# A change to a kernel

A Trainium2 kernel in raw Bass. Each change is traced through the code before it is run; then its result is given, and at the end why.

## The inputs

From the reference program:

~~~python
D_MODEL = 1024
BATCH = 1
SEQ = 1024
DEPTH = 2
GRID_W = 64
CTX_LEN = 256
N_MOD = 6
EPS = 1e-6
ROPE_BASE = 10000.0
QBLK = 128
NEG_INF = -1e30
A_HEADS = 12
A_NOPE = 64
A_ROPE = 32
A_QK = A_NOPE + A_ROPE
A_V = 64
A_Q_LORA = 256
A_KV_LORA = 128
A_IN = A_Q_LORA + A_KV_LORA + A_ROPE
B_GROUPS = 4
B_GDIM = 64
B_WIDTH = B_GROUPS * B_GDIM
EVEN_IN = A_IN + B_WIDTH
EVEN_MIX = A_HEADS * A_V + B_WIDTH
C_HEADS = 12
C_KV_HEADS = 4
C_GROUP = C_HEADS // C_KV_HEADS
C_HDIM = 64
C_WINDOW = 128
C_QW = C_HEADS * C_HDIM
C_KW = C_KV_HEADS * C_HDIM
D_GROUPS = 4
D_GDIM = 64
D_WIDTH = D_GROUPS * D_GDIM
D_WINDOWS = (2, 4, 8, 16)
ODD_IN = C_QW + 2 * C_KW + D_WIDTH
ODD_MIX = C_QW + D_WIDTH
D_FF = 2816
CONV_W = 3
N_EVEN = (DEPTH + 1) // 2
N_ODD = DEPTH // 2
kernel_name = 'hybrid_mla_fnet_swa_pool_dit'
_drawn_inputs = setup_inputs
def setup_inputs(seed: int = 0) -> dict:
    key = jax.random.key(seed)
    ks = iter(jax.random.split(key, 32))
    D = D_MODEL
    def nrm(shape, scale):
        return jax.random.normal(next(ks), shape, jnp.float32) * scale
    def gain(shape):
        return 1.0 + nrm(shape, 0.02)
    return {
        'x': nrm((BATCH, SEQ, D), 1.0),
        'c': nrm((BATCH, D), 1.0),
        'ctx': nrm((BATCH, CTX_LEN, D), 1.0),
        'c_ctx': nrm((D,), 1.0),
        'mod_w': nrm((DEPTH, D, N_MOD * D), 0.5 * D ** -0.5),
        'mod_b': nrm((DEPTH, N_MOD * D), 0.01),
        'norm1_g': gain((DEPTH, D)),
        'norm2_g': gain((DEPTH, D)),
        'mla_w_in': nrm((N_EVEN, D, EVEN_IN), D ** -0.5),
        'mla_cq_g': gain((N_EVEN, A_Q_LORA)),
        'mla_ckv_g': gain((N_EVEN, A_KV_LORA)),
        'mla_w_uq': nrm((N_EVEN, A_Q_LORA, A_HEADS * A_QK), A_Q_LORA ** -0.5),
        'mla_w_ukv': nrm((N_EVEN, A_KV_LORA, A_HEADS * (A_NOPE + A_V)), A_KV_LORA ** -0.5),
        'mla_q_g': gain((N_EVEN, A_QK)),
        'mla_k_g': gain((N_EVEN, A_QK)),
        'fnet_w': nrm((N_EVEN, B_GROUPS, B_GDIM, B_GDIM), B_GDIM ** -0.5),
        'even_w_out': nrm((N_EVEN, EVEN_MIX, D), EVEN_MIX ** -0.5),
        'win_w_in': nrm((N_ODD, D, ODD_IN), D ** -0.5),
        'win_q_g': gain((N_ODD, C_HDIM)),
        'win_k_g': gain((N_ODD, C_HDIM)),
        'win_sink': nrm((N_ODD, C_KV_HEADS, C_GROUP), 0.5),
        'pool_w': nrm((N_ODD, D_GROUPS, D_GDIM, D_GDIM), D_GDIM ** -0.5),
        'pool_scale': 0.5 + nrm((N_ODD, D_WIDTH), 0.1),
        'odd_w_out': nrm((N_ODD, ODD_MIX, D), ODD_MIX ** -0.5),
        'ffn_up': nrm((DEPTH, D, 2 * D_FF), D ** -0.5),
        'ffn_conv_w': nrm((DEPTH, CONV_W, 2 * D_FF), CONV_W ** -0.5),
        'ffn_conv_b': nrm((DEPTH, 2 * D_FF), 0.01),
        'ffn_down': nrm((DEPTH, D_FF, D), D_FF ** -0.5),
    }
def setup_inputs(seed=0):
    import zlib
    import numpy as np
    out = dict(_drawn_inputs(seed))
    spreads = {}
    factors = {'ctx': 3.727,
     'mod_b': 4.363,
     'norm1_g': 8.0,
     'norm2_g': 6.51,
     'mla_cq_g': 8.0,
     'mla_ckv_g': 8.0,
     'mla_q_g': 8.0,
     'mla_k_g': 8.0,
     'win_q_g': 8.0,
     'win_k_g': 8.0,
     'win_sink': 8.0,
     'pool_scale': 4.642,
     'ffn_conv_b': 8.0}
    for name, (base, spread) in spreads.items():
        noise = np.random.default_rng([zlib.crc32(name.encode()), seed]).standard_normal(out[name].shape)
        drawn = base * np.exp(spread * noise) if base else spread * noise
        out[name] = __import__('jax').numpy.asarray(drawn.astype(out[name].dtype))
    for name, factor in factors.items():
        out[name] = (out[name] * factor).astype(out[name].dtype)
    return out
~~~

## The kernel

This version passes the check below. Parts that the changes do not touch are left out, as marked.

~~~python
from contextlib import ExitStack
import numpy as np
import concourse.bass as bass
from concourse import mybir
F32 = mybir.dt.float32
BF16 = mybir.dt.bfloat16
F32R = mybir.dt.float32r
ALU = mybir.AluOpType
ACT = mybir.ActivationFunctionType
AX_X = mybir.AxisListType.X
ds = bass.ds
P = 128
D = 1024
KT = D // P
SEQ, CTX = 1024, 256
T = SEQ + CTX
GRID_W = 64
# ... lines 18 to 20 left out
BANK = 512
CH = [(0, 512), (512, 1024), (1024, 1280)]
STREAMS = [(0, SEQ, 0), (SEQ, T, 1)]
A_HEADS, A_NOPE, A_ROPE, A_V = 12, 64, 32, 64
A_QK = A_NOPE + A_ROPE
A_SCALE = A_QK ** -0.5
C_HEADS, C_KV, C_HD = 12, 4, 64
C_GROUP = C_HEADS // C_KV
C_SCALE = C_HD ** -0.5
# ... lines 30 to 32 left out
C_IDENT, C_ONES, C_BONES, C_R0, C_R1, C_SEL, C_GE, C_LE, C_COSC, C_SINC = [i * P for i in range(10)]
N_CONST = 10 * P
(W_MODB, W_NG, W_CQG, W_CKVG, W_G0, W_G1, W_SINK, W_PS, W_FN, W_PW) = np.cumsum(
    [0, 192, 4 * KT * 2, 2, 1, 2, 2, 12, 2, 256]).tolist()
N_SMALL = W_PW + 256
def constants():
# ... lines 39 to 45 left out
        c[64 + m, C_R0 + 64 + m + 16] = 1
    for b in (0, 64):
# ... lines 48 to 54 stand in the diff
    for b in (0, 64):
        c[b:b + 64, C_COSC + b:C_COSC + b + 64] = np.cos(ang) / 256
        c[b:b + 64, C_SINC + b:C_SINC + b + 64] = -np.sin(ang) / 256
    t = np.arange(SEQ)
    def rope(dim):
        n = dim // 4
        inv = np.float32(10000.0) ** (-np.arange(n, dtype=np.float32) / np.float32(n))
        row, col = (t // GRID_W).astype(np.float32), (t % GRID_W).astype(np.float32)
# ... lines 63 to 79 left out
    half = np.array([1, 2, 4, 8])
# ... lines 81 to 84 left out
def program(nc, a, out):
    ctx = ExitStack()
    with ctx:
        def sb(name, shape, dt=F32):
            return ctx.enter_context(nc.sbuf_tensor(name, shape, dt))
# ... lines 90 to 97 left out
        X = sb("X", [P, KT, T])
        cst = sb("cst", [P, N_CONST])
        sml = sb("sml", [P, N_SMALL])
        mod = sb("mod", [P, DEPTH * N_MOD * KT, 2])
        gsc = sb("gsc", [P, DEPTH * 2 * KT, 2])
        eps = sb("eps", [P, 1])
        identb = sb("identb", [P, P], BF16)
# ... lines 105 to 111 stand in the diff
            assert off + n <= BIGN, (off, n)
            v = BIG[:, off:off + n]
            if len(shape) == 2:
                v = v.rearrange("p (x y) -> p x y", x=shape[0])
            if len(shape) == 3:
                v = v.rearrange("p (x y z) -> p x y z", x=shape[0], y=shape[1])
            return v
        def ps(bank, n, rows=slice(0, P)):
            return PS[rows, bank * BANK:bank * BANK + n]
        ident = cst[:, C_IDENT:C_IDENT + P]
        ones = cst[:, C_ONES:C_ONES + P]
        bones = cst[:, C_BONES:C_BONES + P]
        def moda(layer, which, tile, s, n=1):
            return mod[:, ds((layer * N_MOD + which) * KT + tile, n), s]
        def workspace(tag):
            stack = ExitStack()
            return (stack, stack.enter_context(nc.sbuf_tensor("U" + tag, [P, KT, T], F32)),
                    stack.enter_context(nc.sbuf_tensor("BIG" + tag, [P, BIGN], F32)))
# ... lines 130 to 249 left out
        def linear(tag, w, rhs, K, tiles, tokens, woff, take, prefetch=None):
# ... lines 251 to 253 left out
                s = {n: sem(tag + n) for n in ("w0", "w1", "mm0", "mm1", "taken0", "taken1")}
# ... lines 255 to 281 left out
            def take(dve, m, y):
                for lo, hi, v in [x for x in STREAMS if x[0] < tokens]:
                    xs = X[:, ds(m, 1), lo:hi].rearrange("p o n -> p (o n)")
                    op = dve.scalar_tensor_tensor(out=xs, in0=y[:, lo:hi], scalar=moda(layer, which, m, v), in1=xs,
                                                  op0=ALU.mult, op1=ALU.add)
                return op
# ... lines 288 to 293 left out
                sq = c2.enter_context(nc.sbuf_tensor(tag + "sq", [P, 2, n], F32))
                lnb = c2.enter_context(nc.sbuf_tensor(tag + "lnb", [P, n], F32))
                tt = c2.enter_context(nc.sbuf_tensor(tag + "tt", [P, 2, n], F32))
                s = {n_: sem(tag + n_) for n_ in ("sq", "acc", "ln", "rinv", "t", "uh", "ul")}
# ... lines 298 to 344 left out
        def ffn(layer, n):
# ... lines 346 to 349 left out
            with ExitStack() as c2:
                def buf(name, shape, dt=F32):
                    return c2.enter_context(nc.sbuf_tensor(tag + name, shape, dt))
# ... lines 353 to 377 left out
                def at_least(eng, name, value):
                    if not (isinstance(value, int) and value <= 0):
                        eng.wait_ge(s[name], value)
# ... lines 381 to 490 left out
                def _(dve):
# ... lines 492 to 496 left out
                    def sides(g, place):
                        t_, kind = PLACES[place]
                        q = 4 * g + place
                        x = (cg, cv)[kind]
                        h = psv(UPB[kind])
                        f = kind * FT + 2 * g + t_
                        dve.wait_ge(s["cen"], q + 1)
                        for lo, hi, _ in streams:
                            op = dve.scalar_tensor_tensor(out=x[:, lo + 1:hi], in0=h[:, lo:hi - 1],
                                                          scalar=cw[:, ds(f, 1), 0], in1=x[:, lo + 1:hi],
                                                          op0=ALU.mult, op1=ALU.add)
                        op.then_inc(s["left"], 1)
                        dve.wait_ge(s["left"], q + 1)
                        for lo, hi, _ in streams:
                            op = dve.scalar_tensor_tensor(out=x[:, lo:hi - 1], in0=h[:, lo + 1:hi],
                                                          scalar=cw[:, ds(f, 1), 2], in1=x[:, lo:hi - 1],
                                                          op0=ALU.mult, op1=ALU.add)
                        op.then_inc(s["conv"], 1)
# ... lines 515 to 526 left out
                    def add(g):
                        at_least(dve, "acc", NO * g)
                        for r, (m, c) in enumerate(outs):
                            lo, hi = chunks[c]
                            dve.wait_ge(s["y"], NO * g + r + 1)
                            dve.scalar_tensor_tensor(out=X[:, m, lo:hi], in0=ps(DNB[r % 2], hi - lo),
                                                     scalar=moda(layer, 5, m, 0 if lo < SEQ else 1), in1=X[:, m, lo:hi],
# ... lines 534 to 542 stand in the diff
                        low(g, 3)
# ... lines 544 to 554 left out
        O_H = KT * T
        O_A = O_H + 6 * T
        MIX = big(O_MIX, KT, T)
        H = big(O_H, 6, T)
        def copy_take(dst, tokens):
            def take(dve, m, y):
                return dve.tensor_copy(dst[:, ds(m, 1), :tokens].rearrange("p o n -> p (o n)"), y)
            return take
        V0 = U[:, :, :].rearrange("p k n -> p (k n)")[:, 0:10 * A_HEADS * 65]\
# ... lines 564 to 698 left out
        def heads0():
            o = O_A
            def take(*shape):
                nonlocal o
                v = big(o, *shape)
                o += int(np.prod(shape))
                return v
            qa = [take(T) for _ in range(2)]
            ka = [take(T) for _ in range(2)]
            vs = [take(10, 65) for _ in range(2)]
            wq = [take(256) for _ in range(2)]
# ... lines 710 to 733 stand in the diff
                        eng.wait_ge(s[name], value)
# ... lines 735 to 743 left out
                def _(sp):
                    sp.dma_start(rope[0:A_QK], a["rope0"]).then_inc(s["tab"], 16)
                    def load(p, b):
                        sp.dma_start(wq[b], a["wqk0"][ds(p, 1)].rearrange("o p n -> (o p) n")).then_inc(s[f"w{b}"], 16)
                    load(0, 0)
                    load(1, 1)
                    with sp.Fori(0, 5) as i:
                        sp.wait_ge(s["raw"], 12 * i + 6)
                        load(2 * i + 2, 0)
                        sp.wait_ge(s["raw"], 12 * i + 12)
# ... lines 754 to 768 stand in the diff
                            pool.wait_ge(s["out"], 6 * p + w + 1)
# ... lines 770 to 777 stand in the diff
                        kt, c = units[u]
                        lo, hi = CH[c]
                        at_least(pe, "P", NU * h + u - 1)
                        if u == 0:
                            pe.wait_ge(s["mr"], h + 1)
                        pe.matmul(ps(u % 2, hi - lo), ka[b][0:97, kt * P:(kt + 1) * P], qa[b][0:97, lo:hi],
                                  start=True, stop=True).then_inc(s["S"], 1)
                    def pv(h, b, u):
                        kt, c = units[u]
                        lo, hi = CH[c]
# ... lines 788 to 798 stand in the diff
                        mm.then_inc(s["bc"], 1)
                    def project(p, b, use, w):
                        lo, hi = CH[w % 3]
# ... lines 802 to 808 stand in the diff
                        else:
# ... lines 810 to 812 left out
                        mm.then_inc(s["raw"], 1)
                    def squares(p, w):
# ... lines 815 to 824 stand in the diff
                                project(p, b, use, n)
                            if n:
                                squares(p, n - 1)
# ... lines 828 to 844 stand in the diff
                                mm = pe.matmul(ps(RB + n // 4, BANK, slice(96, 97))[:, (n % 4) * P:(n % 4 + 1) * P],
# ... lines 846 to 855 stand in the diff
                                step(*step_of(u), h + 1, 1 - b, use)
# ... lines 857 to 887 stand in the diff
                        act.wait_ge(s["nt"], 6 * p + w + 1)
                        at_least(act, "rinv", 6 * p + w)
                        act.activation(lnb[0:96, :n], ps(NB, n, slice(0, 96)), ACT.Ln, bias=eps[0:96, 0:1],
                                       scale=1.0 / A_QK).then_inc(s["ln"], 1)
                        act.wait_ge(s["ln"], 6 * p + w + 1)
                        act.activation(ps(NB, n, slice(0, 96)), lnb[0:96, :n], ACT.Exp, scale=-0.5)\
                            .then_inc(s["rinv"], 1)
                    def step(kind, n, p, b):
# ... lines 896 to 900 left out
                        if kind == "row":
# ... lines 902 to 973 stand in the diff
                        step(*step_of(u), 1, 1)
                    with dve.Fori(0, 5) as i:
                        finish(2 * i, i, 0)
                        for u in range(NU):
                            step(*step_of(u), 2 * i + 2, 0)
                        finish(2 * i + 1, i, 1)
# ... lines 980 to 986 stand in the diff
        latent_norms()
# ... lines 988 to 995 left out
        MIX1 = big(0, KT, SEQ)
# ... lines 997 to 1081 left out
        def heads1():
            o = O_B
            def take(*shape):
                nonlocal o
                v = big(o, *shape)
                o += int(np.prod(shape))
                return v
# ... lines 1089 to 1092 left out
            raw = [take(BANK) for _ in range(2)]
            sq = [take(BANK) for _ in range(2)]
            t1 = take(BANK)
            lnb = take(BANK)
            rope = take(2, T)
            qb = [take(SEQ // 2).bitcast(BF16) for _ in range(C_GROUP)]
            kb = take(T // 2).bitcast(BF16)
# ... lines 1100 to 1107 stand in the diff
            NU = len(units)
            NS = 6 + 8 * C_GROUP + C_GROUP
# ... lines 1110 to 1112 left out
            prods = [(0, 0), (0, 1), (0, 2), (1, 0), (1, 1)]
            NW = len(prods)
# ... lines 1115 to 1122 stand in the diff
                        eng.wait_ge(s[name], value)
                def everywhere(stepper, attend, begin, end):
                    for n in range(NS):
                        stepper(n, 0)
                    for g in range(C_KV):
                        for j in range(C_GROUP):
                            for u in range(NU):
                                begin(g, j, u)
                                if g + 1 < C_KV and (j, u) in step_at:
# ... lines 1132 to 1137 stand in the diff
                    for g in range(C_KV):
                        for n in range(2):
                            at_least(sp, "raw", NW * (g - 1) + (3 if n == 0 else 5) if g else 0)
                            sp.dma_start(wt[n], a["wqk1"][2 * g + n].rearrange("p (k n) -> p k n", k=KT))\
# ... lines 1142 to 1147 stand in the diff
                    for g in range(C_KV):
                        b = g % 2
# ... lines 1150 to 1162 left out
                def _(pe):
                    spreads = 0
                    def qk(g, j, u):
                        kt, q0, q1 = units[u]
                        n = (q1 - q0) * P
                        U_ = NU * (C_GROUP * g + j) + u
                        at_least(pe, "P", U_ - 1)
                        if u == 0:
                            pe.wait_ge(s["mr"], C_GROUP * g + j + 1)
                        ends = [(kt - 1 >= q0 and kt < 8, 0, 0), (kt + 1 < q1 and kt < 8, n - P, 1)]
                        last = [e for e in ends if e[0]]
                        mm = pe.matmul(ps(u % 2, n), ka[g % 2][0:65, kt * P:(kt + 1) * P],
                                       qa[g % 2][j][0:65, q0 * P:q1 * P], start=True, stop=not last)
                        for e in last:
                            mm = pe.matmul(ps(u % 2, n)[:, e[1]:e[1] + P], identb[:, :], maskb[:, e[2], :],
                                           start=False, stop=(e is last[-1]))
                        mm.then_inc(s["S"], 1)
                    def pv(g, j, u):
# ... lines 1181 to 1188 stand in the diff
                                mm = pe.matmul(ps(2 + c, BANK, slice(0, 65))[:, (lo - 4 * c) * P:(hi - 4 * c) * P],
                                               V1[:, kt, g, :], pr[u % 2][:, (lo - q0) * P:(hi - q0) * P],
                                               start=(kt == 8), stop=(kt == (4 if c == 0 else 7)))
                        mm.then_inc(s["PV"], 1)
                    def spread(idx, G):
                        nonlocal spreads
                        at_least(pe, "rawc", NW * G + min(idx, NW))
# ... lines 1196 to 1205 stand in the diff
                        at_least(pe, "fin", spreads)
# ... lines 1207 to 1224 left out
                        if 6 <= n < 6 + 8 * C_GROUP:
# ... lines 1226 to 1239 left out
                            mm.then_inc(s["mx"], 1)
                        if n >= 6 + 8 * C_GROUP:
                            j = n - 6 - 8 * C_GROUP
                            pe.wait_ge(s["mn"], C_GROUP * G + j + 1)
                            at_least(pe, "mr", C_GROUP * G + j)
                            for m in range(8):
                                mm = pe.matmul(ps(RB + m // 4, BANK, slice(64, 65))[:, (m % 4) * P:(m % 4 + 1) * P],
# ... lines 1247 to 1256 stand in the diff
                    pe.wait_ge(s["tab"], 16)
                    pe.wait_ge(s["one"], 2)
# ... lines 1259 to 1261 left out
                def _(act):
                    def step(n, G):
# ... lines 1264 to 1269 left out
                            act.activation(raw[n % 2][:, :m], ps(RB, m), ACT.Copy).then_inc(s["rawc"], 1)
                            act.wait_ge(s["rawc"], NW * G + n + 1)
                            act.activation(sq[n % 2][:, :m], raw[n % 2][:, :m], ACT.Square).then_inc(s["sq"], 1)
                        if 0 < n < NW + 1:
# ... lines 1274 to 1281 left out
                            act.activation(ps(NB, m), lnb[:, :m], ACT.Exp, scale=-0.5).then_inc(s["rinv"], 1)
                        if n >= 6 + 8 * C_GROUP:
                            j = n - 6 - 8 * C_GROUP
                            act.wait_ge(s["mrow"], C_GROUP * G + j + 1)
                            act.activation(qa[G % 2][j][64:65, :], PS[64:65, RB * BANK:RB * BANK + SEQ], ACT.Copy)\
                                .then_inc(s["mr"], 1)
                    def attend(g, j, u):
                        _, q0, q1 = units[u]
                        n = (q1 - q0) * P
                        U_ = NU * (C_GROUP * g + j) + u
# ... lines 1292 to 1305 stand in the diff
                    def finish():
# ... lines 1307 to 1323 stand in the diff
                            w = n - 1
# ... lines 1325 to 1328 left out
                            dve.wait_ge(s["sq"], q + 1)
# ... lines 1330 to 1336 left out
                            dve.tensor_tensor(T_, T_, rope[:, 1, lo:hi], ALU.mult).then_inc(s["ts"], 1)
                            dve.wait_ge(s["ts"], q + 1)
                            dve.tensor_tensor(t1[:, :m], t1[:, :m], T_, ALU.add).then_inc(s["ta"], 1)
# ... lines 1340 to 1367 left out
                    def begin(g, j, u):
                        if u == 2 and (g or j):
                            finish()
# ... lines 1371 to 1457 left out
~~~

## The check

Each version is built for the chip and then run in the instruction-level simulator with its race detector on. The run must end, and the outputs must be finite and agree with the reference within bounds. A version can fail by a data race, a semaphore race, a deadlock, NaN or inf, wrong values, a read of memory that it has not written, or a refusal by the build. The simulator fills memory that was never written with NaN and refuses most reads of bytes that still belong to an earlier tile. The race detector takes semaphore waits and drains, with what follows from them, as order. Queue order serves between TensorE's matmuls and transposes, except in the row-tile case below; on another engine it does not order a compute instruction's write after an earlier compute instruction's read, whatever the distance. It also counts as data races, when nothing orders them, two engines on one PSUM bank and 32-partition quadrant, reads included; two matmuls from different row tiles of one tiling mode into one bank and quadrant; and two Pool instructions in which different Q7 cores both read or both write the same 16 partitions, the cores being counted from each operand's start partition. A wait on an engine's compute instruction covers its earlier compute instructions. Most reads of SBUF or PSUM bytes last written under another tensor's name are refused, padding included.

## Change 1, to the kernel above

~~~diff
--- before.py
+++ after.py
@@ -48,7 +48,7 @@
         for m in range(32):
             c[b + m + 32, C_R1 + b + m] = -1
             c[b + m, C_R1 + b + m + 32] = 1
-    c[64, C_SEL:C_SEL + 64] = 1
+    c[64, C_SEL:C_SEL + 64] = c[96, C_SEL:C_SEL + 64] = 1
     c[:, C_GE:C_GE + P] = np.where(i[None, :] >= i[:, None], 0, MASKED)
     c[:, C_LE:C_LE + P] = np.where(i[None, :] <= i[:, None], 0, MASKED)
     ang = 2 * np.pi * np.outer(np.arange(64), np.arange(64)) / 64
@@ -105,7 +105,7 @@
         maskb = sb("maskb", [P, 2, P], BF16)
         rot0 = sb("rot0", [A_QK, 2, A_QK])
         rot1 = sb("rot1", [P, 2, P])
-        BIGN = 33200
+        BIGN = 33590
         PS = ctx.enter_context(nc.psum_tensor("PS", [P, 8 * BANK], F32))
         def big(off, *shape):
             n = int(np.prod(shape))
@@ -534,9 +534,9 @@
                                                      op0=ALU.mult, op1=ALU.add).then_inc(s["acc"], 1)
                     def group(g, before, after):
                         low(g, 1)
-                        sides(g, 0)
                         if before:
                             add(g - 1)
+                        sides(g, 0)
                         low(g, 2)
                         sides(g, 1)
                         product(g, 0)
@@ -710,24 +710,28 @@
             pr = [take(BANK) for _ in range(2)]
             raw = [take(BANK) for _ in range(2)]
             sq = [take(BANK) for _ in range(2)]
+            kx = take(T)
+            sk = take(T)
             t1 = take(BANK)
             lnb = take(BANK)
-            mc = take(10)
+            mc = take(26)
             mcb = take(6).bitcast(BF16)
+            o65 = take(T)
             rope = H[:, 4:6, :]
+            lnr = H[:, 3, :]
             Uf = U[:, :, :].rearrange("p k n -> p (k n)")
             qb = Uf[:, 7800:7800 + T // 2].bitcast(BF16)
             kb = Uf[:, 7800 + T // 2:7800 + T].bitcast(BF16)
-            o65 = big(o, T) if o + T <= BIGN else None
             NU = 22
             units = [(kt, c) for kt in range(10) for c in (0, 1)] + [(8, 2), (9, 2)]
-            assert o65 is not None
+            NM = 26
+            LAST = A_HEADS - 1
             RB, NB, TB = 5, 6, 7
             with ExitStack() as c2:
                 s = {n: sem("h0_" + n) for n in
-                     ("tab", "w0", "w1", "one", "S", "P", "PV", "raw", "rawc", "sq", "nt", "ln", "kr", "rinv",
-                      "t1", "ts", "ta", "out", "cast", "vs", "mx", "mc", "mn", "mrow", "mr", "o", "bc",
-                      "rs", "fin")}
+                     ("tab", "w0", "w1", "one", "zero", "kr", "krc", "krt", "krm", "krp", "krs", "S", "P", "PV", "raw", "rawc",
+                      "sq", "nt", "ln", "rinv", "t1", "ts", "ta", "out", "cast", "vs", "mx", "mc", "mn", "mrow",
+                      "mr", "o", "bc", "lnr", "rs", "fin")}
                 block = c2.enter_context(nc.Block())
                 def at_least(eng, name, value):
                     if not (isinstance(value, int) and value <= 0):
@@ -754,15 +758,17 @@
                         load(2 * i + 3, 1)
                 @block.gpsimd
                 def _(pool):
+                    pool.memset(sk[0:64, :], 0.0).then_inc(s["zero"], 1)
+                    pool.wait_ge(s["zero"], 1)
                     for b in range(2):
                         pool.memset(ka[b][96:97, :], 1.0).then_inc(s["one"], 1)
                     pool.wait_ge(s["one"], 2)
-                    def prep(p, b):
+                    for p in range(A_HEADS):
+                        b = p % 2
                         at_least(pool, "cast", 6 * p)
                         at_least(pool, "PV", NU * (p - 1))
-                        pool.tensor_copy(vs[b], V0[:, :, ds(p, 1), :].rearrange("p t o d -> p t (o d)"))\
-                            .then_inc(s["vs"], 1)
-                        at_least(pool, "mx", 9 * p)
+                        pool.tensor_copy(vs[b], V0[:, :, p, :]).then_inc(s["vs"], 1)
+                        at_least(pool, "mx", NM * p)
                         for w in range(6):
                             lo, hi = CH[w % 3]
                             src, dst = (ka[b], kb) if w < 3 else (qa[b], qb)
@@ -770,8 +776,6 @@
                             if w == 0:
                                 pool.wait_ge(s["vs"], p + 1)
                             pool.tensor_copy(dst[0:A_QK, lo:hi], src[0:A_QK, lo:hi]).then_inc(s["cast"], 1)
-                    for p in range(A_HEADS):
-                        prep(p, p % 2)
                 @block.tensor
                 def _(pe):
                     def qk(h, b, u):
@@ -788,11 +792,12 @@
                         pe.wait_ge(s["P"], NU * h + u + 1)
                         if u == 0:
                             pe.wait_ge(s["vs"], h + 1)
-                            at_least(pe, "o", h)
+                        if u in (0, 1, 20):
+                            at_least(pe, "o", 3 * h - 2 + c)
                         pe.matmul(ps(2 + c, hi - lo, slice(0, 65)), vs[b][:, kt, :], pr[u % 2][:, :hi - lo],
                                   start=(kt == (8 if c == 2 else 0)), stop=(kt == 9)).then_inc(s["PV"], 1)
                     def spread(h):
-                        pe.wait_ge(s["o"], h + 1)
+                        pe.wait_ge(s["o"], 3 * h + 3)
                         for n, (lo, hi) in enumerate(CH):
                             mm = pe.matmul(ps(RB + n, hi - lo, slice(0, 64)), cst[0:65, C_SEL:C_SEL + 64],
                                            o65[0:65, lo:hi], start=True, stop=True)
@@ -802,7 +807,7 @@
                         if w == 0:
                             pe.wait_ge(s[f"w{b}"], 16 * use + 16)
                             at_least(pe, "fin", p - 1)
-                        at_least(pe, "rawc", 6 * p + w)
+                        at_least(pe, "sq", 6 * p + w)
                         if w < 3:
                             mm = pe.matmul(ps(RB, hi - lo, slice(0, 64)), wq[b][:, 192:256], H[:, 2, lo:hi],
                                            start=True, stop=True)
@@ -815,10 +820,13 @@
                         lo, hi = CH[w % 3]
                         pe.wait_ge(s["sq"], 6 * p + w + 1)
                         at_least(pe, "out", 6 * p + w)
-                        pe.matmul(ps(NB, hi - lo, slice(0, A_QK)), ones[0:A_QK, 0:A_QK], sq[w % 2][0:A_QK, :hi - lo],
-                                  start=True, stop=True)
-                        pe.matmul(ps(TB, hi - lo, slice(0, A_QK)), rot0[:, 0 if w >= 3 else 1, :],
-                                  raw[w % 2][0:A_QK, :hi - lo], start=True, stop=True).then_inc(s["nt"], 1)
+                        src = sk[0:A_QK, lo:hi] if w < 3 else sq[w % 2][0:A_QK, :hi - lo]
+                        mm = pe.matmul(ps(NB, hi - lo, slice(0, A_QK)), ones[0:A_QK, 0:A_QK], src,
+                                       start=True, stop=True)
+                        if 3 <= w < 5:
+                            mm = pe.matmul(ps(TB, hi - lo, slice(0, A_QK)), rot0[:, 0, :],
+                                           raw[w % 2][0:A_QK, :hi - lo], start=True, stop=True)
+                        mm.then_inc(s["nt"], 1)
                     def step(kind, n, p, b, use):
                         if kind == "prep":
                             if n < 6:
@@ -828,17 +836,15 @@
                         if kind == "max" and n < 8:
                             if n == 0:
                                 pe.wait_ge(s["cast"], 6 * p + 6)
-                            at_least(pe, "mc", 9 * p + n)
                             for c, (lo, hi) in enumerate(CH):
-                                mm = pe.matmul(ps(RB + c, hi - lo), qb[0:A_QK, n * P:(n + 1) * P],
-                                               kb[0:A_QK, lo:hi], start=True, stop=True)
-                            mm.then_inc(s["mx"], 1)
+                                at_least(pe, "mc", NM * p + max(3 * n + c - 2, 0))
+                                pe.matmul(ps(RB + c, hi - lo), qb[0:A_QK, n * P:(n + 1) * P],
+                                          kb[0:A_QK, lo:hi], start=True, stop=True).then_inc(s["mx"], 1)
                         if kind == "max" and n == 8:
-                            pe.wait_ge(s["mc"], 9 * p + n)
                             for c in range(2):
-                                mm = pe.matmul(ps(RB + c, CTX), qb[0:A_QK, SEQ + c * P:SEQ + (c + 1) * P],
-                                               kb[0:A_QK, SEQ:T], start=True, stop=True)
-                            mm.then_inc(s["mx"], 1)
+                                pe.wait_ge(s["mc"], NM * p + 3 * n + c - 2)
+                                pe.matmul(ps(RB + c, CTX), qb[0:A_QK, SEQ + c * P:SEQ + (c + 1) * P],
+                                          kb[0:A_QK, SEQ:T], start=True, stop=True).then_inc(s["mx"], 1)
                         if kind == "row":
                             pe.wait_ge(s["mn"], p + 1)
                             for n in range(10):
@@ -846,10 +852,11 @@
                                                mcb[:, n:n + 1], identb[:, :], start=True, stop=True)
                             mm.then_inc(s["mrow"], 1)
                     def head(h, b, use, prep, before):
-                        qk(h, b, 0)
                         for u in range(NU):
                             if u + 1 < NU:
                                 qk(h, b, u + 1)
+                            elif prep:
+                                qk(h + 1, 1 - b, 0)
                             if u == 1 and before:
                                 spread(h - 1)
                             if prep:
@@ -857,31 +864,44 @@
                             pv(h, b, u)
                     pe.wait_ge(s["tab"], 16)
                     pe.wait_ge(s["one"], 2)
+                    for c, (lo, hi) in enumerate(CH):
+                        pe.wait_ge(s["kr"], 1)
+                        pe.wait_ge(s["zero"], 1)
+                        mm = pe.matmul(ps(RB + c, hi - lo, slice(0, A_QK)), rot0[:, 1, :], sk[0:A_QK, lo:hi],
+                                       start=True, stop=True)
+                    mm.then_inc(s["krm"], 1)
+                    pe.wait_ge(s["krc"], 1)
+                    pe.wait_ge(s["krs"], 1)
                     for u in range(NU):
                         step(*step_of(u), 0, 0, 0)
+                    qk(0, 0, 0)
                     head(0, 0, 0, True, False)
                     with pe.Fori(0, 5) as i:
                         head(2 * i + 1, 1, i + 1, True, True)
                         head(2 * i + 2, 0, i + 1, True, True)
-                    head(11, 1, 0, False, True)
-                    spread(11)
+                    head(LAST, 1, 0, False, True)
+                    spread(LAST)
                 @block.scalar
                 def _(act):
                     def project(p, w):
                         lo, hi = CH[w % 3]
                         n = hi - lo
                         act.wait_ge(s["raw"], 6 * p + w + 1)
-                        at_least(act, "nt", 6 * p + w - 1)
-                        at_least(act, "t1", 6 * p + w - 1)
                         if w < 3:
-                            act.activation(raw[w % 2][0:64, :n], ps(RB, n, slice(0, 64)), ACT.Copy).then_inc(s["rawc"], 1)
-                            act.activation(raw[w % 2][64:96, :n], H[0:32, 3, lo:hi], ACT.Copy).then_inc(s["kr"], 1)
+                            at_least(act, "out", 6 * p)
+                            act.activation(kx[0:64, lo:hi], ps(RB, n, slice(0, 64)), ACT.Copy,
+                                           scale=sml[0:64, W_G0 + 1:W_G0 + 2]).then_inc(s["rawc"], 1)
+                            act.activation(sk[0:64, lo:hi], ps(RB, n, slice(0, 64)), ACT.Square).then_inc(s["sq"], 1)
                         else:
-                            act.activation(raw[w % 2][0:96, :n], ps(RB, n, slice(0, 96)), ACT.Copy).then_inc(s["rawc"], 1)
-                        act.wait_ge(s["rawc"], 6 * p + w + 1)
-                        if w < 3:
-                            act.wait_ge(s["kr"], 3 * p + w + 1)
-                        act.activation(sq[w % 2][0:96, :n], raw[w % 2][0:96, :n], ACT.Square).then_inc(s["sq"], 1)
+                            at_least(act, "nt", 6 * p + w - 1)
+                            if w == 3:
+                                at_least(act, "out", 6 * p)
+                            if w == 5:
+                                act.wait_ge(s["t1"], 2 * p + 1)
+                            act.activation(raw[w % 2][0:96, :n], ps(RB, n, slice(0, 96)), ACT.Copy)\
+                                .then_inc(s["rawc"], 1)
+                            act.activation(sq[w % 2][0:96, :n], ps(RB, n, slice(0, 96)), ACT.Square)\
+                                .then_inc(s["sq"], 1)
                     def inverse(p, w):
                         lo, hi = CH[w % 3]
                         n = hi - lo
@@ -902,72 +922,113 @@
                             act.wait_ge(s["mrow"], p + 1)
                             act.activation(qa[b][96:97, :], PS[96:97, RB * BANK:RB * BANK + T], ACT.Copy)\
                                 .then_inc(s["mr"], 1)
-                    def head(h, b, prep):
+                    def exps(h, u):
+                        lo, hi = CH[units[u][1]]
+                        act.wait_ge(s["S"], NU * h + u + 1)
+                        at_least(act, "PV", NU * h + u - 1)
+                        act.activation(pr[u % 2][:, :hi - lo], ps(u % 2, hi - lo), ACT.Exp, scale=A_SCALE)\
+                            .then_inc(s["P"], 1)
+                    def inverse_sum(h):
+                        act.wait_ge(s["bc"], h + 1)
+                        at_least(act, "rs", h)
+                        r = PS[0:64, RB * BANK:RB * BANK + T]
+                        act.activation(lnr[0:64, :], r, ACT.Ln).then_inc(s["lnr"], 1)
+                        act.wait_ge(s["lnr"], h + 1)
+                        act.activation(r, lnr[0:64, :], ACT.Exp, scale=-1.0).then_inc(s["rs"], 1)
+                    def head(h, b, prep, before):
                         for u in range(NU):
-                            lo, hi = CH[units[u][1]]
-                            act.wait_ge(s["S"], NU * h + u + 1)
-                            at_least(act, "PV", NU * h + u - 1)
-                            act.activation(pr[u % 2][:, :hi - lo], ps(u % 2, hi - lo), ACT.Exp, scale=A_SCALE)\
-                                .then_inc(s["P"], 1)
+                            if u + 1 < NU:
+                                exps(h, u + 1)
+                            elif prep:
+                                exps(h + 1, 0)
+                            if u == 1 and before:
+                                inverse_sum(h - 1)
                             if prep:
                                 step(*step_of(u), h + 1, 1 - b)
                         act.wait_ge(s["PV"], NU * h + NU)
                         at_least(act, "fin", h)
-                        act.activation(o65[0:65, :], PS[0:65, 2 * BANK:2 * BANK + T], ACT.Copy).then_inc(s["o"], 1)
+                        for c, (lo, hi) in enumerate(CH):
+                            act.activation(o65[0:65, lo:hi], ps(2 + c, hi - lo, slice(0, 65)), ACT.Copy)\
+                                .then_inc(s["o"], 1)
+                    act.wait_ge(s["zero"], 1)
+                    act.activation(sk[64:96, :], H[0:32, 3, :], ACT.Copy).then_inc(s["kr"], 1)
+                    act.wait_ge(s["krm"], 1)
+                    act.wait_ge(s["krt"], 1)
+                    act.activation(sk[64:96, :], H[0:32, 3, :], ACT.Square).then_inc(s["krs"], 1)
+                    act.wait_ge(s["krs"], 1)
                     for u in range(NU):
                         step(*step_of(u), 0, 0)
-                    head(0, 0, True)
+                    exps(0, 0)
+                    head(0, 0, True, False)
                     with act.Fori(0, 5) as i:
-                        head(2 * i + 1, 1, True)
-                        head(2 * i + 2, 0, True)
-                    head(11, 1, False)
+                        head(2 * i + 1, 1, True, True)
+                        head(2 * i + 2, 0, True, True)
+                    head(LAST, 1, False, True)
+                    inverse_sum(LAST)
                 @block.vector
                 def _(dve):
                     def finish(h, tile, half):
-                        dve.wait_ge(s["bc"], h + 1)
-                        r = PS[0:64, RB * BANK:RB * BANK + T]
-                        dve.reciprocal(r, r).then_inc(s["rs"], 1)
                         dve.wait_ge(s["rs"], h + 1)
                         dve.tensor_tensor(MIX[64 * half:64 * half + 64, ds(tile, 1), :].rearrange("p o n -> p (o n)"),
-                                          o65[0:64, :], r, ALU.mult).then_inc(s["fin"], 1)
+                                          o65[0:64, :], PS[0:64, RB * BANK:RB * BANK + T], ALU.mult)\
+                            .then_inc(s["fin"], 1)
                     def unit(p, b, w):
                         lo, hi = CH[w % 3]
                         n = hi - lo
-                        g = sml[0:96, W_G0 + (0 if w >= 3 else 1):W_G0 + (1 if w >= 3 else 2)]
-                        dst = qa[b] if w >= 3 else ka[b]
+                        g = sml[0:96, W_G0:W_G0 + 1]
+                        norm_ = ps(NB, n, slice(0, 96))
+                        if w < 3:
+                            dve.wait_ge(s["rinv"], 6 * p + w + 1)
+                            dve.tensor_tensor(ka[b][0:96, lo:hi], kx[0:96, lo:hi], norm_, ALU.mult)\
+                                .then_inc(s["out"], 1)
+                            return
+                        x = raw[w % 2][0:96, :n]
+                        if w == 5:
+                            dve.wait_ge(s["rinv"], 6 * p + w + 1)
+                            dve.scalar_tensor_tensor(out=qa[b][0:96, lo:hi], in0=x, scalar=g, in1=norm_,
+                                                     op0=ALU.mult, op1=ALU.mult).then_inc(s["out"], 1)
+                            return
+                        v = 2 * p + w - 3
                         dve.wait_ge(s["sq"], 6 * p + w + 1)
                         at_least(dve, "out", 6 * p + w)
-                        dve.scalar_tensor_tensor(out=t1[0:96, :n], in0=raw[w % 2][0:96, :n], scalar=g,
+                        dve.scalar_tensor_tensor(out=t1[0:96, :n], in0=x, scalar=g,
                                                  in1=rope[0:96, 0, lo:hi], op0=ALU.mult, op1=ALU.mult)\
                             .then_inc(s["t1"], 1)
                         dve.wait_ge(s["nt"], 6 * p + w + 1)
                         T_ = ps(TB, n, slice(0, 96))
                         dve.tensor_tensor(T_, T_, rope[0:96, 1, lo:hi], ALU.mult).then_inc(s["ts"], 1)
-                        dve.wait_ge(s["ts"], 6 * p + w + 1)
+                        dve.wait_ge(s["ts"], v + 1)
                         dve.tensor_tensor(t1[0:96, :n], t1[0:96, :n], T_, ALU.add).then_inc(s["ta"], 1)
-                        dve.wait_ge(s["ta"], 6 * p + w + 1)
+                        dve.wait_ge(s["ta"], v + 1)
                         dve.wait_ge(s["rinv"], 6 * p + w + 1)
-                        dve.tensor_tensor(dst[0:96, lo:hi], t1[0:96, :n], ps(NB, n, slice(0, 96)), ALU.mult)\
-                            .then_inc(s["out"], 1)
+                        dve.tensor_tensor(qa[b][0:96, lo:hi], t1[0:96, :n], norm_, ALU.mult).then_inc(s["out"], 1)
                     def step(kind, n, p, b):
                         if kind == "prep" and n:
                             unit(p, b, n - 1)
                         if kind == "max":
-                            dve.wait_ge(s["mx"], 9 * p + n + 1)
-                            if n == 0:
-                                at_least(dve, "mn", p)
-                            if n < 8:
-                                op = dve.reduce_max(mc[:, n:n + 1], PS[:, RB * BANK:RB * BANK + T], AX_X)
-                            else:
-                                op = dve.reduce_max(
-                                    mc[:, 8:10], PS[:, RB * BANK:(RB + 2) * BANK].rearrange("p (x y) -> p x y", x=2)
-                                    [:, :, 0:CTX], AX_X)
-                            op.then_inc(s["mc"], 1)
+                            for c, (lo, hi) in enumerate(CH if n < 8 else CH[2:] * 2):
+                                r = 3 * n + c
+                                dve.wait_ge(s["mx"], NM * p + r + 1)
+                                if r == 0:
+                                    at_least(dve, "mn", p)
+                                dve.reduce_max(mc[:, r:r + 1], ps(RB + c, hi - lo), AX_X).then_inc(s["mc"], 1)
                         if kind == "row":
-                            dve.wait_ge(s["mc"], 9 * p + 9)
+                            dve.wait_ge(s["mc"], NM * p + NM)
                             at_least(dve, "mrow", p)
-                            dve.tensor_scalar(mcb[:, 0:10], mc, -1.0, None, ALU.mult).then_inc(s["mn"], 1)
+                            dve.tensor_reduce(mcb[:, 0:8], mc[:, 0:24].rearrange("p (x y) -> p x y", y=3), AX_X,
+                                              ALU.max, negate=True)
+                            dve.tensor_scalar(mcb[:, 8:10], mc[:, 24:26], -1.0, None, ALU.mult).then_inc(s["mn"], 1)
                     dve.wait_ge(s["tab"], 16)
+                    dve.wait_ge(s["kr"], 1)
+                    dve.scalar_tensor_tensor(out=kx[64:96, :], in0=sk[64:96, :], scalar=sml[64:96, W_G0 + 1:W_G0 + 2],
+                                             in1=rope[64:96, 0, :], op0=ALU.mult, op1=ALU.mult).then_inc(s["krt"], 1)
+                    dve.wait_ge(s["krm"], 1)
+                    T_ = PS[64:96, RB * BANK:RB * BANK + T]
+                    dve.tensor_tensor(T_, T_, rope[64:96, 1, :], ALU.mult).then_inc(s["krp"], 1)
+                    dve.wait_ge(s["krt"], 1)
+                    dve.wait_ge(s["krp"], 1)
+                    dve.tensor_tensor(kx[64:96, :], kx[64:96, :], T_, ALU.add).then_inc(s["krc"], 1)
+                    dve.wait_ge(s["krc"], 1)
                     for u in range(NU):
                         step(*step_of(u), 0, 0)
                     for u in range(NU):
@@ -980,7 +1041,7 @@
                         for u in range(NU):
                             step(*step_of(u), 2 * i + 3, 1)
                     finish(10, 5, 0)
-                    finish(11, 5, 1)
+                    finish(LAST, 5, 1)
         mods()
         norm(0, 0, T)
         linear("in0_", a["w_in0"], U, KT, 6, T, O_A, copy_take(H, T))
@@ -1100,8 +1161,8 @@
             mc = take(C_GROUP * 8)
             mcb = take(C_GROUP * 4).bitcast(BF16)
             s8 = take(C_HEADS)
-            o65 = take(SEQ)
-            es = X[64:65, 0:4, SEQ:T]
+            o97 = take(SEQ)
+            lnr = take(SEQ)
             RB, NB, TB = 5, 6, 7
             WIN = [(max(t - 1, 0), min(t + 2, 8)) for t in range(8)]
             units = [(8, 0, 4), (8, 4, 8), (9, 0, 4), (9, 4, 8)] + [(t, *WIN[t]) for t in range(8)]
@@ -1115,8 +1176,8 @@
             with ExitStack() as c2:
                 s = {n: sem("h1_" + n) for n in
                      ("tab", "w0", "w1", "one", "s8", "S", "P", "PV", "raw", "rawc", "sq", "nt", "ln", "rinv",
-                      "t1", "ts", "ta", "out", "cast", "mx", "mc", "mn", "mrow", "mr", "o", "es", "os", "bc",
-                      "rs", "fin")}
+                      "t1", "ts", "ta", "out", "cast", "mx", "mc", "mn", "mrow", "mr", "o", "es", "zero",
+                      "bc", "lnr", "rs", "fin")}
                 block = c2.enter_context(nc.Block())
                 def at_least(eng, name, value):
                     if value > 0:
@@ -1132,6 +1193,9 @@
                                     stepper(step_at[j, u], g + 1)
                                 attend(g, j, u)
                             end(g, j)
+                def following(g, j, u):
+                    n = NU * (C_GROUP * g + j) + u + 1
+                    return (n // NU // C_GROUP, n // NU % C_GROUP, n % NU) if n < NU * C_HEADS else None
                 @block.sync
                 def _(sp):
                     sp.dma_start(rope, a["rope1"]).then_inc(s["tab"], 16)
@@ -1142,6 +1206,8 @@
                                 .then_inc(s[f"w{n}"], 16)
                 @block.gpsimd
                 def _(pool):
+                    pool.memset(o97[64:97, :], 0.0).then_inc(s["zero"], 1)
+                    pool.wait_ge(s["zero"], 1)
                     for b in range(2):
                         pool.memset(ka[b][64:65, :], 1.0).then_inc(s["one"], 1)
                     pool.wait_ge(s["one"], 2)
@@ -1181,8 +1247,8 @@
                         kt, q0, q1 = units[u]
                         U_ = NU * (C_GROUP * g + j) + u
                         pe.wait_ge(s["P"], U_ + 1)
-                        if u == 0:
-                            at_least(pe, "o", C_GROUP * g + j)
+                        if u < 2:
+                            at_least(pe, "o", 2 * (C_GROUP * g + j) - 1 + u)
                         for c in range(2):
                             lo, hi = max(q0, 4 * c), min(q1, 4 * c + 4)
                             if lo < hi:
@@ -1196,10 +1262,11 @@
                         at_least(pe, "out", NW * G + min(max(idx - 1, 0), NW))
                         at_least(pe, "mc", 8 * C_GROUP * G + min(max(idx - 6, 0), 8 * C_GROUP))
                         at_least(pe, "mr", C_GROUP * G + max(idx - 6 - 8 * C_GROUP, 0))
-                        pe.wait_ge(s["os"], spreads + 1)
+                        pe.wait_ge(s["o"], 2 * spreads + 2)
+                        pe.wait_ge(s["es"], spreads + 1)
                         for c in range(2):
-                            mm = pe.matmul(ps(RB + c, BANK, slice(0, 64)), cst[0:65, C_SEL:C_SEL + 64],
-                                           o65[0:65, c * BANK:(c + 1) * BANK], start=True, stop=True)
+                            mm = pe.matmul(ps(RB + c, BANK, slice(0, 64)), cst[0:97, C_SEL:C_SEL + 64],
+                                           o97[0:97, c * BANK:(c + 1) * BANK], start=True, stop=True)
                         mm.then_inc(s["bc"], 1)
                         spreads += 1
                     def step(n, G):
@@ -1247,10 +1314,10 @@
                                                mcb[:, 8 * j + m:8 * j + m + 1], identb[:, :], start=True, stop=True)
                             mm.then_inc(s["mrow"], 1)
                     def begin(g, j, u):
-                        if u == 0:
-                            qk(g, j, 0)
-                        if u + 1 < NU:
-                            qk(g, j, u + 1)
+                        if (g, j, u) == (0, 0, 0):
+                            qk(0, 0, 0)
+                        if following(g, j, u):
+                            qk(*following(g, j, u))
                         if u == 2 and (g or j):
                             G = g + 1
                             spread(sum(pl < (j, u) for pl in places) if G < C_KV else 0, G)
@@ -1292,14 +1359,32 @@
                         act.wait_ge(s["S"], U_ + 1)
                         at_least(act, "PV", U_ - 1)
                         act.activation(pr[u % 2][:, :n], ps(u % 2, n), ACT.Exp, scale=C_SCALE).then_inc(s["P"], 1)
+                    def begin(g, j, u):
+                        if (g, j, u) == (0, 0, 0):
+                            attend(0, 0, 0)
+                        if following(g, j, u):
+                            attend(*following(g, j, u))
+                        if u == 2 and (g or j):
+                            inverse_sum(C_GROUP * g + j - 1)
+                    def inverse_sum(h):
+                        act.wait_ge(s["bc"], h + 1)
+                        at_least(act, "rs", h)
+                        r = PS[0:64, RB * BANK:RB * BANK + SEQ]
+                        act.activation(lnr[0:64, :], r, ACT.Ln).then_inc(s["lnr"], 1)
+                        act.wait_ge(s["lnr"], h + 1)
+                        act.activation(r, lnr[0:64, :], ACT.Exp, scale=-1.0).then_inc(s["rs"], 1)
                     def end(g, j):
                         h = C_GROUP * g + j
                         act.wait_ge(s["PV"], NU * (h + 1))
                         at_least(act, "fin", h)
-                        act.activation(o65[0:65, :], PS[0:65, 2 * BANK:2 * BANK + SEQ], ACT.Copy).then_inc(s["o"], 1)
-                        act.activation(es, qa[g % 2][j][64:65, :].rearrange("p (x y) -> p x y", x=4), ACT.Exp,
-                                       scale=C_SCALE, bias=sml[64:65, W_SINK + h:W_SINK + h + 1]).then_inc(s["es"], 1)
-                    everywhere(step, attend, lambda g, j, u: None, end)
+                        for c in range(2):
+                            act.activation(o97[0:65, c * BANK:(c + 1) * BANK], ps(2 + c, BANK, slice(0, 65)), ACT.Copy)\
+                                .then_inc(s["o"], 1)
+                        act.activation(o97[96:97, :], qa[g % 2][j][64:65, :], ACT.Exp, scale=C_SCALE,
+                                       bias=sml[64:65, W_SINK + h:W_SINK + h + 1]).then_inc(s["es"], 1)
+                    act.wait_ge(s["zero"], 1)
+                    everywhere(step, lambda g, j, u: None, begin, end)
+                    inverse_sum(C_HEADS - 1)
                 @block.vector
                 def _(dve):
                     heads = 0
@@ -1307,17 +1392,10 @@
                         nonlocal heads
                         h = heads
                         heads += 1
-                        dve.wait_ge(s["o"], h + 1)
-                        dve.wait_ge(s["es"], h + 1)
-                        row = o65[64:65, :].rearrange("p (x y) -> p x y", x=4)
-                        dve.tensor_tensor(row, row, es, ALU.add).then_inc(s["os"], 1)
-                        dve.wait_ge(s["bc"], h + 1)
-                        r = PS[0:64, RB * BANK:RB * BANK + SEQ]
-                        dve.reciprocal(r, r).then_inc(s["rs"], 1)
                         dve.wait_ge(s["rs"], h + 1)
                         half = 64 * (h % 2)
-                        dve.tensor_tensor(MIX1[half:half + 64, h // 2, :], o65[0:64, :], r, ALU.mult)\
-                            .then_inc(s["fin"], 1)
+                        dve.tensor_tensor(MIX1[half:half + 64, h // 2, :], o97[0:64, :],
+                                          PS[0:64, RB * BANK:RB * BANK + SEQ], ALU.mult).then_inc(s["fin"], 1)
                     def step(n, G):
                         b = G % 2
                         if 0 < n < NW + 1:
~~~

### Trace

**Step 1: hunks in order.**
- constants: row 96 of the C_SEL block also becomes one.
- BIGN grows from 33200 to 33590.
- ffn DVE `group`: `sides(g, 0)` moves behind `add(g - 1)`.
- heads0 buffers: adds kx and sk [T], mc of 26, o65 by `take`, and lnr = H[:,3,:]. New semaphores are zero, krc, krt, krm, krp, krs and lnr.
- heads0 Pool: memsets sk[0:64]; the head loop is unrolled; mx is counted in NM = 26.
- heads0 PE: per-chunk o, mx and mc; k squares come from sk; rotation only for w = 3, 4; a prologue in banks 5 to 7; qk(h+1, 0) moves to u = 21 of head h.
- heads0 ACT: k goes to kx and sk, exps run one unit ahead, inverse_sum is Ln then Exp, and o65 is copied in three parts.
- heads0 DVE: reciprocal removed, k rope done once, w = 5 without rope, per-bank maxima.
- heads1: o97 with the sink on row 96, lnr, o counted by two, look-ahead across heads, and the es and os additions removed.

**Step 2: space.** heads0 starts at O_A = 10240 + 7680 = 17920. It takes qa 2560, ka 2560, vs 1300, wq 512, pr, raw and sq 3072, kx and sk 2560, t1 and lnb 1024, mc and mcb 32, o65 1280, which is 14900. The end is 32820, below 33590.

SBUF bytes: X 40960, U 40960, BIG 134360, cst 5120, sml 789*4 = 3156, mod 768, gsc 256, eps 4, identb 256, maskb 512, rot0 768, rot1 1024. The sum is 228144 of 229376. The old sum was 226584, already above the 208 KiB left after a 16 KiB scratch carveout, so one of that size does not apply here. Lines 90 to 97 and O_B are left out; heads1 grows by 1024 words against an unseen base. The printed sum leaves 1232 bytes of the 229376 before any carveout or reserve.

**Step 3: ffn.** Can add(g-1), now ahead of sides(g,0), wait for something that sides(g,0) releases? It waits for `y` at NO*(g-1)+r+1. The PE stream that raises y is left out. The old order already put add before low(g,2) and sides(g,1), so only a dependence on sides(g,0) could bite. The printed lines show none; this stays open.

**Step 4: heads0 prologue.** Pool zeroes sk[0:64] and raises zero. ACT waits, copies H[0:32,3] to sk[64:96], kr = 1. DVE waits tab and kr and writes kx[64:96], krt = 1; its SBUF operands all start at partition 64. PE waits kr and zero, writes banks 5 to 7 from sk, krm = 1. DVE waits krm, scales T_, krp, then adds, krc. ACT squares into sk[64:96] only after krm and krt, so both readers are finished, and krm orders its earlier write too. PE waits krc and krs before it reuses the banks. There is no cycle. sk[0:64] is zero during the rotation.

Does lnr overwrite H[:,3] too early? ACT's last read of it raises krs, which ACT itself waits for. That wait closes the write after read.

**Step 5: the k path.** For p, w < 3: ACT waits `out` 6p, so DVE's kx reads are finished; PE's sk reads precede nt, rinv and out. PE squares waits sq 6p+w+1 and reads sk[0:96]. The DVE product waits rinv, which ACT issues after the kx copy. Bank RB is reused after sq 6p+w, raised by ACT's second read. rawc has lost its waiters but keeps its increments. Copy with a pointer scale is an ordinary ACTIVATE operand in the Trainium skill (ScalarE activation tables).

**Step 6: the q path.** raw[1] serves w = 3 and 5. At w = 5 ACT waits nt 6p+4 (PE's read at w = 3) and t1 2p+1 (DVE's). At w = 3 `out` 6p covers w = 5 of p-1. At w = 4 the same earlier wait covers raw[0], and nt 6p+3 covers sq[0]. t1, ts and ta rise twice per head: v+1 is 2p+1 at w = 3 and 2p+2 at w = 4. At w = 5 the sine term is dropped; those columns are context tokens 1024 to 1279. Their table rows lie in left-out lines, but `t = np.arange(SEQ)` gives positions to SEQ tokens only.

**Step 7: maxima.** PE for r = 3n+c needs mc ≥ 26p + r-2, exactly the read of r-3 from that bank: n = 1, c = 0 needs 1; n = 7, c = 2 needs 21; n = 8, c = 1 needs 23. For n = 0 the banks come from prep; cast 6p+6 follows out, which follows the last RB, NB and TB reads. DVE takes r = 24, 25 from `CH[2:] * 2`, 256 wide. Rows: mc[0:24] in threes gives 8 values, then 2 more. The bf16 output is a maximum, not an accumulation. mn is raised by the second instruction and covers the first; mcb's PE reader is covered by mrow.

**Step 8: look-ahead in heads0.** At u = 21 PE issues qk(h+1,0), waiting P 22h+21 (exps(h,20), bank 0's reader) and mr h+2. Could the row step itself sit at u = 21, behind this wait? step_of is left out. There are 7 + 9 + 1 = 17 steps for 22 slots, so nothing printed forces slot 21; a row there would hang. ACT: exps(h+1,0) waits PV 22h+21, pv(h,20), which PE issues before. o65 copies wait PV 22h+22. pv(h+1,0) waits o 3h+1, pv(h+1,1) 3h+2, u = 20 3h+3: each matches its bank's copy. At h = 0 all are skipped. From head 10 the last look-ahead is qk(11,1,0).

**Step 9: denominators.** spread(h) waits o 3h+3 and raises bc. ACT waits bc, Ln to lnr, waits lnr, Exp back, rs. DVE waits rs and multiplies, fin. PE's project(p,0) waits fin p-1; ACT's next o65 write waits fin h. The last head has spread(11), inverse_sum(11) and finish(11). Sums are positive, so Ln is finite.

**Step 10: heads1.** Pool zeroes o97[64:97]; ACT waits zero before writing row 64 or 96. The matmul contracts 97 rows: ones at 64 and 96 only, rows 65 to 95 zero, so the result is sum plus sink. o counts: pv u = 0 needs 2h-1, u = 1 needs 2h; spread needs 2h+2 and es h+1. Head 0 skips. The next o97 write waits fin h, which follows rs and bc. DVE's o97 read follows rs, bc and o.

Look-ahead at (2,11) needs mr 3(g+1)+1 only, the third step from the end, so even a final step at (2,11) leaves it raised earlier. NU = 12 keeps the bank parity. ACT calls inverse_sum at u = 2, as PE's spread and DVE's finish do. `at_least(pe, "fin", spreads)` still holds later RB writes back.

**Step 11: weighing.** No race, wrong count or unwritten read appears in the printed lines. What remains is a hang through left-out code (step_of's last slot, or y depending on sides(g,0)), then a space refusal. The riskiest new access is ACT's Square over sk[64:96], closed by `act.wait_ge(s["krm"], 1)` and `act.wait_ge(s["krt"], 1)`. The forecast is that the version will pass.

Verdict before the run: it passes the check (chance of passing: 77 in 100).

### Result

The version passed the check.

## Why change 1 passed

A near version failed with a semaphore race:

~~~text
SemaphoreRace: DVE (I-2762) waits for semaphore $150 h0_krc >= 1, which can be met by DVE (I-2759) (incremented it to 1) and also by Activation (I-2070) (incremented it to 2): on hardware the wait may pass after either.
~~~

From that version to this one:

~~~diff
--- before.py
+++ after.py
@@ -730,5 +730,5 @@
             with ExitStack() as c2:
                 s = {n: sem("h0_" + n) for n in
-                     ("tab", "w0", "w1", "one", "zero", "kr", "krc", "krt", "krm", "S", "P", "PV", "raw", "rawc",
+                     ("tab", "w0", "w1", "one", "zero", "kr", "krc", "krt", "krm", "krp", "krs", "S", "P", "PV", "raw", "rawc",
                       "sq", "nt", "ln", "rinv", "t1", "ts", "ta", "out", "cast", "vs", "mx", "mc", "mn", "mrow",
                       "mr", "o", "bc", "lnr", "rs", "fin")}
@@ -871,5 +871,6 @@
                                        start=True, stop=True)
                     mm.then_inc(s["krm"], 1)
-                    pe.wait_ge(s["krc"], 3)
+                    pe.wait_ge(s["krc"], 1)
+                    pe.wait_ge(s["krs"], 1)
                     for u in range(NU):
                         step(*step_of(u), 0, 0, 0)
@@ -954,6 +955,6 @@
                     act.wait_ge(s["krm"], 1)
                     act.wait_ge(s["krt"], 1)
-                    act.activation(sk[64:96, :], H[0:32, 3, :], ACT.Square).then_inc(s["krc"], 1)
-                    act.wait_ge(s["krc"], 3)
+                    act.activation(sk[64:96, :], H[0:32, 3, :], ACT.Square).then_inc(s["krs"], 1)
+                    act.wait_ge(s["krs"], 1)
                     for u in range(NU):
                         step(*step_of(u), 0, 0)
@@ -1024,9 +1025,9 @@
                     dve.wait_ge(s["krm"], 1)
                     T_ = PS[64:96, RB * BANK:RB * BANK + T]
-                    dve.tensor_tensor(T_, T_, rope[64:96, 1, :], ALU.mult).then_inc(s["krc"], 1)
+                    dve.tensor_tensor(T_, T_, rope[64:96, 1, :], ALU.mult).then_inc(s["krp"], 1)
                     dve.wait_ge(s["krt"], 1)
+                    dve.wait_ge(s["krp"], 1)
+                    dve.tensor_tensor(kx[64:96, :], kx[64:96, :], T_, ALU.add).then_inc(s["krc"], 1)
                     dve.wait_ge(s["krc"], 1)
-                    dve.tensor_tensor(kx[64:96, :], kx[64:96, :], T_, ALU.add).then_inc(s["krc"], 1)
-                    dve.wait_ge(s["krc"], 3)
                     for u in range(NU):
                         step(*step_of(u), 0, 0)
~~~

The most fragile place is the one-time key rope in the prologue, where DVE and ACT finish independent work after `krm` and `krt`. DVE multiplies `T_` in PSUM and must see that product finished before the add. ACT meanwhile squares into `sk[64:96, :]`.

The near version counted the multiply, the Square and the add on one semaphore, `krc`. DVE then waited for `krc` at 1. ACT needed only `krm` and `krt`, so its Square could supply that 1 first and the add could read an unfinished `T_`. The message says this: the wait I-2762 can be met by DVE I-2759 (the multiply, DVE's only increment of `krc` before that wait) or by Activation I-2070 (the Square, ACT's only increment of `krc`). The rule that a wait must not be meetable by an increment that it does not count and that is ordered neither after the wait nor after the increments it counts comes from the check and its message.

Here each event has its own semaphore: `krp` for the multiply, `krs` for the Square, `krc` for the add. `dve.wait_ge(s["krp"], 1)` therefore names one producer. PE waits for both `krc` and `krs` before it reuses the banks and `sk`. In the printed lines each of the three has one increment, at one place outside any loop. No chip run of either version is shown.

The trace in hindsight. The forecast was right. Step 4 decided the prologue: it follows `krp`, `krc` and `krs` in order and finds no cycle. It never asks whether a count could be met by another engine's increment, which is the fault next door, so the real risk is closed only in part. Step 11 names the Square's write after read instead. Step 1 lists the Pool head loop as unrolled by the change, but it was a Python loop before too, and the change only inlines `prep` into it. The recounted figures hold: heads0 ends at 32820, 228144 bytes, `o` at 3h+1 to 3h+3, `mc` at 1, 21 and 23. The pass settles, for the build and the simulator, step 3's doubt about `y`, step 2's space and step 8's doubt about a row step in slot 21. Step 6's missing rope for context columns, step 8's slots and step 2's total rested on left-out lines.

To carry over. When a change adds a short multi-engine prologue, list for each semaphore every instruction that increments it, and check that no intermediate wait can be met by another engine's increment that is ordered neither after the wait nor after the increments it counts.
